# A change to a kernel

A Trainium2 kernel in raw Bass. Each change is traced through the code before it is run; then its result is given, and at the end why.

## The inputs

From the reference program:

~~~python
D_MODEL = 1024
BATCH = 1
SEQ = 256
DEPTH = 2
SB_HEAD_DIM = 64
SB_HEADS = D_MODEL // 128
SB_WIDTH = SB_HEADS * SB_HEAD_DIM
SB_BLOCK = 128
SSM_GROUP = 16
SSM_WIDTH = D_MODEL // 4
SSM_GROUPS = SSM_WIDTH // SSM_GROUP
SSM_STATE = 64
SSM_DT_MIN = 1e-3
SSM_DT_MAX = 1e-1
SSM_MAX_RE = -1e-4
CONV_WIDTH = D_MODEL // 4
CONV_K = 3
N_BRANCH = 3
IN_SIZES = (SB_WIDTH, SB_WIDTH, SB_WIDTH, SSM_WIDTH, CONV_WIDTH, CONV_WIDTH, CONV_WIDTH, N_BRANCH * D_MODEL)
IN_COLS = sum(IN_SIZES)
IN_SPLITS = [sum(IN_SIZES[:i + 1]) for i in range(len(IN_SIZES) - 1)]
FF_DIM = 7 * D_MODEL // 2
N_EXPERTS = 8
TOP_K = 2
N_DENSE = (DEPTH + 1) // 2
N_MOE = DEPTH // 2
EPS = 1e-6
kernel_name = 'hybrid_sb_s5_shortconv_moe_trunk'
~~~

The reference program's inputs, by name, type and shape:

~~~text
x: float32 [1, 256, 1024]
norm_mix: float32 [2, 1024]
w_in: float32 [2, 1024, 5632]
ssm_lambda_re: float32 [2, 16, 64]
ssm_lambda_im: float32 [2, 16, 64]
ssm_log_dt: float32 [2, 16]
ssm_b_re: float32 [2, 16, 64, 16]
ssm_b_im: float32 [2, 16, 64, 16]
ssm_c_re: float32 [2, 16, 16, 64]
ssm_c_im: float32 [2, 16, 16, 64]
ssm_d: float32 [2, 256]
ssm_w_glu: float32 [2, 256, 256]
conv_w: float32 [2, 3, 256]
w_br_a: float32 [2, 512, 1024]
w_br_b: float32 [2, 256, 1024]
w_br_c: float32 [2, 256, 1024]
w_out: float32 [2, 1024, 1024]
norm_ffn: float32 [2, 1024]
dense_w_gate: float32 [1, 1024, 3584]
dense_w_up: float32 [1, 1024, 3584]
dense_w_down: float32 [1, 3584, 1024]
moe_w_router: float32 [1, 1024, 8]
moe_w_gate: float32 [1, 8, 1024, 3584]
moe_w_up: float32 [1, 8, 1024, 3584]
moe_w_down: float32 [1, 8, 3584, 1024]
final_norm: float32 [1024]
~~~

## The kernel

This version passes the check below. Parts that the changes do not touch are left out, as marked.

~~~python
import math
import concourse.bass as bass
from concourse import mybir
from contextlib import ExitStack
def trunk_kernel(nc, x, gain_mix, w_in, lam_re, lam_im, log_dt, b_re, b_im, c_re, c_im, ssm_d, w_glu,
                 conv_w, w_br_a, w_br_b, w_br_c, w_out, gain_ffn, dense_gate, dense_up, dense_down,
                 w_router, moe_gate, moe_up, moe_down, gain_final, out):
    F32 = mybir.dt.float32
    F32R = mybir.dt.float32r
    I32 = mybir.dt.int32
    BF16 = mybir.dt.bfloat16
    ALU = mybir.AluOpType
    ACT = mybir.ActivationFunctionType
    AX = mybir.AxisListType
    P = 128
    L = x.shape[0]
    D = x.shape[1]
    DEPTH = w_in.shape[0]
    KT = D // P
    TT = L // P
    UC = 256
    UW = UC * KT
    DH = 64
    QW = w_br_a.shape[1]
    HEADS = QW // DH
    HB = 4
    NB = HEADS // HB
    CW = w_br_b.shape[1]
    CT = CW // P
    GH = b_re.shape[3]
    SJ = b_re.shape[1] * b_re.shape[2] // P
    FF = dense_gate.shape[2]
    NHC = FF // UC
    FT = UC // P
    NE = w_router.shape[2]
    SLOTS = 96
    ROUNDS = -(-L // SLOTS)
    CAND = ROUNDS * NE
    EPS = 1e-6
    SCALE = DH ** -0.5
    GATE0 = 3 * QW + 4 * CW
    def cols(w, c):
        return w[:, c:c + UC].rearrange("(k p) n -> p k n", p=P)
    def rows(w):
        return w.rearrange("(k p) n -> p k n", p=P)
    GU = D // UC
    MIXER = (["q0", "q1", "k0", "k1", "v0", "v1", "u0", "h0", "b0", "c0"] + [f"gC{n}" for n in range(GU)]
             + ["gA0"] + [f"brA{n}" for n in range(QW // UC)] + [f"gA{n}" for n in range(1, GU)]
             + [f"gB{n}" for n in range(GU)] + [f"wo{n}" for n in range(GU)])
    DENSE = []
# ... lines 51 to 53 left out
    GRP = 32
    NG = SLOTS // GRP
    NSET = 2
    HW = FF // NSET
    CHUNK = HW // 4
    FTILES = HW // P
    HALF_UNITS = 8
    D_UNITS = FTILES // 2
    USED = NSET * (KT + D_UNITS)
    UNROLLED = NE - 1
    assert KT == HALF_UNITS and HALF_UNITS * HW == D_UNITS * UW and NG == 3
    def item_blocks(i):
        return [("gu", 0, i, 0), ("gu", 0, i, 1), ("gu", 1, i, 0), ("gu", 1, i, 1), ("d", 0, i), ("d", 1, i)]
    BLOCKS = item_blocks(0)[:-1]
# ... lines 68 to 71 left out
    LOOP_AT = len(BLOCKS) - 6
    assert LOOP_AT % 2 == 0
    def units_in(kind):
        return HALF_UNITS if kind == "gu" else D_UNITS
    def uses_in(kind):
        return HALF_UNITS // 2 if kind == "gu" else D_UNITS
    def span_of(kind, u):
        size = HW if kind == "gu" else UW
        return u * size, u * size + size
# ... lines 81 to 88 left out
    BLOCK_AT = {b: n for n, b in enumerate(BLOCKS)}
    FULL_STEP = [FULL_AT[LOOP_AT + 4 + h][u] - FULL_AT[LOOP_AT - 2 + h][u] if u < D_UNITS else 2
                 for h in range(2) for u in range(HALF_UNITS)]
    assert USED_AT[LOOP_AT] == UNROLLED * USED
    def used_through(n, u):
        return USED_AT[n] + (u // 2 if BLOCKS[n][0] == "gu" else u) + 1
    def freed_at(n, u):
        lo, hi = span_of(BLOCKS[n][0], u)
        kind = BLOCKS[n - 2][0]
        return max(used_through(n - 2, v) for v in range(units_in(kind))
                   if span_of(kind, v)[0] < hi and lo < span_of(kind, v)[1])
    OUT_COLS = D // 2
    OUT_ROUNDS = [[(0, 0, 0, 0, 0), (0, 0, 1, 0, 1), (0, 0, 2, 0, 2), (0, 1, 2, 0, 3)],
                  [(0, 1, 0, 1, 0), (0, 1, 1, 1, 1), (1, 1, 0, 1, 2), (1, 1, 1, 1, 3)],
                  [(1, 0, 0, 0, 0), (1, 0, 1, 0, 1), (1, 0, 2, 0, 2), (1, 1, 2, 0, 3)]]
    RING = 7
    PARTS = 3
    STREAM = [(0, n) for n in MIXER + DENSE] + [(1, n) for n in MIXER]
    SPLIT = [u for u in STREAM if not u[1].startswith("br")]
    assert STREAM[-RING:] == SPLIT[-RING:] and CW == UC
    S0 = len(SPLIT)
    AHEAD = 3
    GATE_OF = {"A": 0, "B": 1, "C": 2}
    def mixer_source(l, name):
        n = int(name[-1])
        if name[:-1] in ("q", "k", "v"):
            return cols(w_in[l], QW * "qkv".index(name[0]) + UC * n)
        if name[:-1] in ("u", "h", "b", "c"):
            return cols(w_in[l], 3 * QW + CW * "uhbc".index(name[0]))
        if name[0] == "g":
            return cols(w_in[l], GATE0 + GATE_OF[name[1]] * D + UC * n)
        if name[:2] == "br":
            w = {"A": w_br_a, "B": w_br_b, "C": w_br_c}[name[2]]
            return rows(w[l, UC * n:UC * n + UC, :])
        return cols(w_out[l], UC * n)
    def unit_of(kind, t):
        if kind in ("q", "k", "v", "u", "h", "b", "c"):
            return f"{kind}{t}"
        if kind in ("gA", "gB", "gC", "wo") and t % 2 == 0:
            return f"{kind}{t // 2}"
        return None
    STEPS = [("q", 0), ("q", 1), ("k", 0), ("k", 1), ("v", 0), ("v", 1), ("z", 0), ("bbT", 0),
             ("u", 0), ("softplus", 0), ("h", 0), ("b", 0), ("c", 0), ("tail", 0)]
    BU_AFTER = [0, 1, 3, 4, 6, 7, 9, 10]
    YS_AFTER = [3, 4, 6, 7, 9, 10, 12, 13]
# ... lines 134 to 149 left out
    STEPS.append(("glu", 0))
    STEPS += [("gB", t) for t in range(KT)]
    STEPS += [("wo", t) for t in range(KT)]
    GROUPS = [("in", t) for t in range(KT * TT // 4)]
    NOT_WORK = ("z", "softplus", "tail", "attend", "ys", "gelu")
    for l in range(DEPTH):
        GROUPS.append(("rms", l, 0))
        GROUPS += [(l, *s) for s in STEPS if s[0] not in NOT_WORK]
        GROUPS.append(("rms", l, 1))
        if l == 0:
            GROUPS += [("dense", t) for t in range(NHC * FT)]
    GROUPS += [("router", 0), ("tok", 0), ("logits", 0)] + [("tok", t) for t in range(1, 2 * TT)] + [("rank", 0)]
    GROUPS += [("gather0", half) for half in range(2)]
    WB = 3
    assert NE % 2 == 0
    INDEX = {g: n for n, g in enumerate(GROUPS)}
    class Group:
        def __init__(self, key):
            self.n = INDEX[key]
            self.bank = self.n % WB
            self.done = self.n + 1
    XQ = D // 4
    routed = nc.dram_tensor("routed", [CAND * SLOTS, D], F32).ap()
    routed_quarters = routed.rearrange("r (f d) -> (r f) d", d=XQ)
    ctx = ExitStack()
    with ctx:
        def sb(name, shape, dt=F32):
            return ctx.enter_context(nc.sbuf_tensor(name, shape, dt))
        def sem(name):
            return ctx.enter_context(nc.semaphore(name))
        ring = sb("ring", [P, RING, UW])
        with ExitStack() as before_experts:
            br_slot = before_experts.enter_context(nc.sbuf_tensor("br_slot", [P, UW], F32))
            parts = before_experts.enter_context(nc.sbuf_tensor("parts", [P, PARTS, 2, UW], F32R))
# ... lines 184 to 187 left out
        ident = sb("ident", [P, P])
# ... lines 189 to 194 left out
        gains = sb("gains", [P, 2 * DEPTH, KT])
        lam = sb("lam", [P, 2, DEPTH * SJ])
        logdt = sb("logdt", [P, DEPTH * SJ])
        bias = sb("bias", [P, 2])
# ... lines 199 to 210 left out
        ARENA = 16392
        arena = sb("arena", [P, ARENA])
        at = [0]
        def carve(n):
            at[0] += n
            assert at[0] <= ARENA, at[0]
            return arena[:, at[0] - n:at[0]]
# ... lines 218 to 220 left out
        AW = L + P
# ... lines 222 to 234 left out
        MERGED_AT = at[0]
        merged = carve(KT * L).rearrange("p (t n) -> p t n", n=L)
        xnT = merged
        x_in = arena[:, 0:TT * D].rearrange("p (t n) -> p t n", n=D)
        at[0] = 0
        hid = carve(2 * L).rearrange("p (b n) -> p b n", b=2)
        x_parts = [xs[:, q * KT * L:(q + 1) * KT * L].rearrange("p (k n) -> p k n", n=L) for q in range(2)]
        h_parts = hs[:, :].rearrange("p (b q f n) -> p b q f n", b=2, q=2, n=L)
        at[0] = 0
        EW = NG * CHUNK
# ... lines 245 to 272 left out
        XC = CAND - NE
# ... lines 274 to 295 left out
        scaled_pair = attn[:, :, :].rearrange("p h n -> p (h n)")[:, 0:4 * L].rearrange("p (b q n) -> p b q n", b=2, q=2)
        def squares_of(l, part, k):
            if part == 0:
                return xnT[:, k, :]
            if l == DEPTH - 1:
                return late_squares[:, k, :]
            return qT[:, k, :] if k < KT // 2 else v_tiles[:, k - KT // 2, :]
        items = sb("items", [P, CAND + 3], I32)
        places = sb("places", [P, 2, TT], I32)
        quarters = sb("quarters", [P, 2, TT, 4], I32)
        zeros = kT.rearrange("p t n -> p (t n)")
        y_late = hT[:, :, :].rearrange("p k n -> p (k n)").rearrange("p (t n) -> p t n", n=D)
        acc = ctx.enter_context(nc.psum_tensor("acc", [P, 4, 512], F32))
        ssm_y = ctx.enter_context(nc.psum_tensor("ssm_y", [P, CT, L], F32))
        work = ctx.enter_context(nc.psum_tensor("work", [P, WB, 512], F32))
        attn_z = acc[:, :, 0:AW]
# ... lines 312 to 315 left out
        slot_full = [sem(f"slot_full{n}") for n in range(RING)]
        work_done = sem("work_done")
        x_loaded = [sem(f"x_loaded{half}") for half in range(2)]
        params_loaded = sem("params_loaded")
        ssm_loaded = sem("ssm_loaded")
        glu_loaded = sem("glu_loaded")
        wr_loaded = sem("wr_loaded")
        row_loaded = sem("row_loaded")
        consts_made = sem("consts_made")
        h_ready = sem("h_ready")
        sum_ready = sem("sum_ready")
        sq_ready = sem("sq_ready")
        rstd_ready = sem("rstd_ready")
        xn_ready = sem("xn_ready")
        q_ready = sem("q_ready")
        k_ready = sem("k_ready")
        v_ready = sem("v_ready")
        z_done = sem("z_done")
        log_ready = sem("log_ready")
# ... lines 335 to 367 left out
        hi_ready = sem("hi_ready")
        lo_ready = sem("lo_ready")
# ... lines 370 to 372 left out
        xs_hi_ready = sem("xs_hi_ready")
        xs_ready = sem("xs_ready")
# ... lines 375 to 412 left out
        rms_read = sem("rms_read")
# ... lines 414 to 427 left out
        DENSE_TILES = NHC * FT
        IN_BANKS = KT * TT // 4
        H_MIXED = [IN_BANKS, IN_BANKS + KT + 4]
        GATES = ["C", "A", "B"]
        def gate_number(l, branch, t):
            return (l * len(GATES) + GATES.index(branch)) * KT + t
# ... lines 434 to 452 left out
            if kind[0] == "g" and kind[1:] in GATES:
                return gate_used, gate_number(l, kind[1], t) + 1
            return {"q": (q_ready, 2 * l + t + 1), "k": (k_ready, 2 * l + t + 1), "v": (v_ready, 2 * l + t + 1),
                    "bbT": (bbT_ready, l + 1), "u": (u_ready, l + 1), "h": (h_conv_ready, l + 1),
                    "b": (b_conv_ready, l + 1), "c": (conv_u_ready, l + 1), "bu": (bu_read, l * SJ + t + 1),
                    "glu": (glu_ready, l + 1), "wo": (h_ready, H_MIXED[l] + t + 1)}[kind]
        PARAMS = 2 + 2 + 2 * DEPTH + 2
        HALF = KT // 2
        def unit_view(flat, name):
            n = D if name[0] == "D" or name[:2] == "br" else UC
            return flat.rearrange("p (k n) -> p k n", n=n)
        def moe_view(n, u):
            kind = BLOCKS[n][0]
            lo, hi = span_of(kind, u)
            flat = halves[n % 2][:, lo:hi]
            return flat.rearrange("p (k n) -> p k n", n=D) if kind == "d" else flat
        def used_up(l, name):
            n = int(name[-1]) if name[0] not in "GUD" else int(name[1:])
            if name[0] == "D":
                return down_done, n + 1
            if name[0] == "G":
                return half_done, n + 1
            if name[0] == "U":
                return work_done, Group(("dense", n * FT + FT - 1)).done
            if name[:2] in ("gA", "gB", "gC", "wo"):
                return work_done, Group((l, name[:2], 2 * n + 1)).done
            return work_done, Group((l, name[0], n)).done
        class Splitter:
            def __init__(self, split):
                self.split, self.next = split, 0
            def upto(self, l, name):
                while self.next < min(SPLIT.index((l, name)) + AHEAD, S0):
                    self.split(self.next)
                    self.next += 1
            def upto_first(self, n):
                while self.next < n:
                    self.split(self.next)
                    self.next += 1
        @block.sync
        def _(sp):
            for half in range(2):
                dh = slice(half * D // 2, (half + 1) * D // 2)
                sp.dma_start(x_in[:, :, dh], x[:, dh].rearrange("(t p) d -> p t d", p=P))\
                    .then_inc(x_loaded[half], 16)
            for n, (l, name) in enumerate(STREAM):
                if n == 1:
                    sp.wait_ge(params_loaded, 16 * PARAMS)
                if name in ("gC0", "gB0"):
                    if name == "gB0":
                        sp.wait_ge(work_done, Group((l, "gC", KT - 1)).done)
                    elif l:
                        sp.wait_ge(work_done, Group((l - 1, "gB", KT - 1)).done)
                    w = w_br_c[l] if name == "gC0" else w_br_b[l]
                    sp.dma_start(unit_view(br_slot[:, :], "br"), rows(w)).then_inc(br_full, 16)
                if n >= RING:
                    old_l, old = STREAM[n - RING]
                    if old[:2] == "br":
                        sp.wait_ge(work_done, Group((old_l, "g" + old[2], KT - 1)).done)
                    else:
                        sp.wait_ge(lo_ready, SPLIT.index((old_l, old)) + 1)
                if name[0] in "GUD":
                    c = int(name[1:])
                    src = {"G": dense_gate, "U": dense_up, "D": dense_down}[name[0]][0]
                    src = rows(src[UC * c:UC * c + UC, :]) if name[0] == "D" else cols(src, UC * c)
                else:
                    src = mixer_source(l, name)
                sp.dma_start(unit_view(ring[:, n % RING, :], name), src).then_inc(slot_full[n % RING], 16)
            def load_unit(n, u, e, first_item=False):
                kind, which = BLOCKS[n][:2]
# ... lines 522 to 534 left out
            def load_rows(i, c):
                if not isinstance(i, int) or i > 1:
                    sp.wait_ge(xe_ready, i - 1)
                else:
                    sp.wait_ge(routed_stored, 16 * 2 * TT * 4)
                blocks = routed_quarters.rearrange("(c p g) n -> c p (g n)", p=P, g=NG)
                block = (blocks[c:c + 1, :, :] if isinstance(c, int) else blocks[bass.ds(c, 1), :, :])
                sp.dma_start(x_rows, block.rearrange("a p n -> (a p) n")).then_inc(x_rows_loaded, 16)
            def store_rows(i, c):
                sp.wait_ge(y_high, i + 1)
                sp.wait_ge(y_low, i + 1)
                block = (routed[c * SLOTS:c * SLOTS + SLOTS, :] if isinstance(c, int) else
                         routed.rearrange("(c s) d -> c s d", s=SLOTS)[bass.ds(c, 1), :, :]
                         .rearrange("a s d -> (a s) d"))
                sp.dma_start(block, y_out[0:SLOTS, :]).then_inc(y_stored, 16)
            def load_block(n, e, waited=0, shift=0):
                for u in range(units_in(BLOCKS[n][0])):
                    if freed_at(n, u) > waited:
                        waited = freed_at(n, u)
                        sp.wait_ge(unit_used, shift + waited)
                    load_unit(n, u, e, BLOCKS[n][2] == 0)
                return waited
            for u in range(HALF_UNITS):
                lo, hi = span_of("gu", u)
                behind = max(m for m in range(RING)
                             if (len(STREAM) + m) % RING in range(lo // UW, (hi - 1) // UW + 1))
                sp.wait_ge(lo_ready, S0 + behind - RING + 1)
                load_unit(0, u, 0, True)
            sp.wait_ge(work_done, Group((DEPTH - 1, "gB", KT - 1)).done)
            sp.wait_ge(work_done, Group((DEPTH - 1, "wo", KT - 1)).done)
            for u in range(HALF_UNITS):
# ... lines 566 to 601 left out
        def _(pe):
            def begin(g):
                if g.n >= WB:
                    pe.wait_ge(*reader(GROUPS[g.n - WB]))
                return work[:, g.bank, :]
            def weights(l, name):
                s = SPLIT.index((l, name))
                pe.wait_ge(lo_ready, s + 1)
                return [unit_view(parts[:, s % PARTS, q, :], name) for q in range(2)]
            def raw_weights(l, name):
                n = STREAM.index((l, name))
                pe.wait_ge(slot_full[n % RING], 16 * (n // RING + 1))
                return unit_view(ring[:, n % RING, :], name)
            def three(a, b, ia, ib):
                return [(a[x][ia], b[y][ib]) for x, y in ((0, 0), (0, 1), (1, 0))]
            def x_tile(k, tokens=slice(0, L)):
                return (slice(0, P), k, tokens)
            def await_x(event, k):
                pe.wait_ge(xs_ready, event * KT + k + 1)
            def accumulate(out_ap, pairs, start=True, stop=True, shared=False):
                for n, (a, b) in enumerate(pairs):
                    last = nc.tensor.matmul(out_ap, a, b, start=start and n == 0,
                                            stop=stop and n == len(pairs) - 1, skip_group_check=shared)
                return last
            def sum_squares(l, part):
                g = Group(("rms", l, part))
                bank = begin(g)
                if (l, part) == (DEPTH - 1, 1):
                    pe.wait_ge(sum_ready, DEPTH * (KT - 1))
                    for t in range(TT):
                        last = nc.tensor.matmul(bank[:, t:t + 1], rstd[:, t * P:t * P + P], neg_ones[:, 0:1],
                                                start=True, stop=True)
                    last.then_inc(work_done, 1)
                    return
                if part == 1:
                    pe.wait_ge(sum_ready, (l + 1) * (KT - 1))
                    nc.tensor.matmul(bank[:, 0:L], neg_ones[:, :], rstd[:, :], start=True, stop=True)\
                        .then_inc(work_done, 1)
                    return
                for k in range(KT):
                    pe.wait_ge(sq_ready, (2 * l + part) * KT + k + 1)
                    last = nc.tensor.matmul(bank[:, 0:L], neg_ones[:, :], xnT[:, k, :], start=k == 0,
                                            stop=k == KT - 1)
                last.then_inc(work_done, 1)
            pe.wait_ge(consts_made, 4)
            for t in range(KT * TT // 4):
                if t % (IN_BANKS // 2) == 0:
                    pe.wait_ge(x_loaded[t // (IN_BANKS // 2)], 16)
                g = Group(("in", t))
                bank = begin(g)
                for q in range(4):
                    k, tt = (4 * t + q) // TT, (4 * t + q) % TT
                    last = nc.tensor.transpose(bank[:, q * P:q * P + P], x_in[:, tt, k * P:k * P + P],
                                               ident[:, :])
                last.then_inc(work_done, 1)
            for l in range(DEPTH):
                sum_squares(l, 0)
                for kind, t in STEPS:
                    if kind in ("gelu", "softplus") or (l, kind, t) == (0, "wo", KT - 1):
                        continue
                    g = None if kind in NOT_WORK else Group((l, kind, t))
                    if (kind, t) == ("gB", KT - 1):
                        bank = last_banks[1]
                    elif (kind, t) == ("wo", 1):
                        continue
                    else:
                        bank = None if g is None else begin(g)
                    if kind in ("q", "k", "u", "h", "b", "c"):
                        w = weights(l, f"{kind}{t}")
                        for k in range(KT):
                            if kind == "q" and t == 0:
                                await_x(3 * l, k)
                            for q in range(2):
                                pairs = three(w, x_parts, x_tile(k, slice(q * P, q * P + P)), x_tile(k))
                                last = accumulate(bank[:, q * L:q * L + L], pairs, start=k == 0 and q == 0,
                                                  stop=k == KT - 1, shared=True)
                        last.then_inc(work_done, 1)
# ... lines 679 to 751 left out
                        def gate_product(to, t):
                            w = weights(l, f"{kind}{t // 2}")
                            tile = slice((t % 2) * P, (t % 2) * P + P)
                            pairs = []
                            for k in range(KT):
                                pairs += three(w, x_parts, x_tile(k, tile), x_tile(k))
                            return accumulate(to[:, 0:L], pairs)
# ... lines 759 to 816 left out
                def dense_down_product(c):
                    w = weights(0, f"D{c}")
                    pe.wait_ge(hid_split, (c + 1) * FT)
                    for f in range(FT):
                        for n in range(KT):
                            pairs = three(w, [h_parts[:, c % 2, q, f, :] for q in range(2)],
                                          (slice(0, P), f, slice(n * P, n * P + P)), slice(0, P))
                            last = accumulate(acc[:, n // 2, (n % 2) * L:(n % 2) * L + L], pairs,
                                              start=c == 0 and f == 0 and n % 2 == 0,
                                              stop=c == NHC - 1 and f == FT - 1, shared=True)
                    last.then_inc(down_done, 1)
# ... lines 828 to 854 left out
            def score(k):
                pe.wait_ge(hg_ready, k + 1)
                return nc.tensor.matmul(router[0:NE, 0:L], wr[:, k, :], h_gained[:, k, :], start=k == 0,
                                        stop=k == KT - 1)
            def turn_tokens(t):
                bank = begin(Group(("tok", t)))
                for q in range(4):
                    last = nc.tensor.transpose(bank[:, q * P:q * P + P],
                                               h_gained[:, t % 2 * 4 + q, t // 2 * P:t // 2 * P + P], ident[:, :])
                last.then_inc(work_done, 1)
            def turn_residual(t):
                for q in range(4):
                    last = nc.tensor.transpose(acc[:, t, q * P:q * P + P],
                                               hT[:, t % 2 * 4 + q, t // 2 * P:t // 2 * P + P], ident[:, :])
                last.then_inc(h_turned, 1)
# ... lines 870 to 893 left out
            def gather_half(half):
                bank = begin(Group(("gather0", half)))
                for q in range(HALF):
                    d = (half * HALF + q) * P
                    last = accumulate(bank[:, q * SLOTS:q * SLOTS + SLOTS],
                                      [(xn_tok[:, t, d:d + P], pick[:, t, 0:SLOTS]) for t in range(TT)])
                last.then_inc(work_done, 1)
# ... lines 901 to 904 left out
            def unit(n, u, i):
                sem_no = n % 2 * HALF_UNITS + u
                if isinstance(i, int):
                    pe.wait_ge(moe_full[sem_no], 16 * FULL_AT[n][u])
                else:
                    pe.wait_ge(moe_full[sem_no], i * (16 * FULL_STEP[sem_no])
                               + 16 * (FULL_AT[n][u] - UNROLLED * FULL_STEP[sem_no]))
                return moe_view(n, u)
            def block_of(kind, which, i, part):
                key = (kind, which, i if isinstance(i, int) else UNROLLED)
                return BLOCK_AT[key + (part,) if kind == "gu" else key]
# ... lines 916 to 991 left out
        def _(act):
            chain = [0]
            def link(ins):
                chain[0] += 1
                ins.then_inc(act_chain, 1)
                act.wait_ge(act_chain, chain[0])
            def arrived(g):
                act.wait_ge(work_done, g.done)
                return work[:, g.bank, :]
            act.dma_start(lam[:, 0, :], lam_re.rearrange("p l j -> p (l j)")).then_inc(params_loaded, 16)
            act.dma_start(lam[:, 1, :], lam_im.rearrange("p l j -> p (l j)")).then_inc(params_loaded, 16)
            for par in range(2):
                src = log_dt[par:par + 1].rearrange("q l j -> q (l j)").to_broadcast([P // 2, DEPTH * SJ])
                act.dma_start(logdt[par * (P // 2):par * (P // 2) + P // 2, :], src).then_inc(params_loaded, 16)
            for l in range(DEPTH):
                act.dma_start(gains[:, 2 * l, :], gain_mix[l]).then_inc(params_loaded, 16)
                act.dma_start(gains[:, 2 * l + 1, :], gain_ffn[l]).then_inc(params_loaded, 16)
            act.dma_start(dskip[:, :, :], ssm_d).then_inc(params_loaded, 16)
            act.dma_start(convw[:, :, :, :], conv_w).then_inc(params_loaded, 16)
            act.dma_start(wr[:, :, :], rows(w_router[0])).then_inc(wr_loaded, 16)
            def split(s):
                n = STREAM.index(SPLIT[s])
                act.wait_ge(slot_full[n % RING], 16 * (n // RING + 1))
                if s >= PARTS:
                    act.wait_ge(*used_up(*SPLIT[s - PARTS]))
                nc.scalar.activation(parts[:, s % PARTS, 0, :], ring[:, n % RING, :], ACT.Copy)\
                    .then_inc(hi_ready, 1)
            splits = Splitter(split)
            def x_high(src, source, value):
                for k in range(KT):
                    act.wait_ge(source, value(k))
                    nc.scalar.activation(x_parts[0][:, k, :], src[:, k, :], ACT.Copy).then_inc(xs_hi_ready, 1)
            def square(l, part, k):
                if part == 1:
                    act.wait_ge(h_ready, H_MIXED[l] + k + 1)
                else:
                    act.wait_ge(h_ready, H_MIXED[l] - 4 + k // 2 + 1)
                nc.scalar.activation(squares_of(l, part, k), hT[:, k, :], ACT.Square).then_inc(sq_ready, 1)
            def dense_x_high(k):
                act.wait_ge(xn_ready, KT + k + 1)
                if k < KT - 1:
                    act.wait_ge(x_spent, k + 1)
                else:
                    act.wait_ge(work_done, Group((0, "wo", KT - 1)).done)
                nc.scalar.activation(x_parts[0][:, k, :], xnT[:, k, :], ACT.Copy).then_inc(xs_hi_ready, 1)
            def root_mean_square(l, part):
                bank = arrived(Group(("rms", l, part)))
                by_token = (l, part) == (DEPTH - 1, 1)
                dst, n = (token_rstd, TT) if by_token else (rstd[:, :], L)
                nc.scalar.activation(dst, bank[:, 0:n], ACT.Ln, bias=bias[:, 0:1], scale=-1.0 / D)\
                    .then_inc(rms_read, 1)
                act.wait_ge(rms_read, 2 * l + part + 1)
                nc.scalar.activation(dst, dst, ACT.Exp, scale=-0.5).then_inc(rstd_ready, 1)
            act.wait_ge(consts_made, 4)
            act.preload_act_table_set("natural_log_exp_and_others")
            for k in range(KT):
                square(0, 0, k)
            splits.upto_first(1)
            root_mean_square(0, 0)
            x_high(xnT, xn_ready, lambda k: k + 1)
            splits.upto_first(AHEAD)
            act.wait_ge(params_loaded, 16 * PARAMS)
            nc.scalar.activation(dt, logdt[:, :], ACT.Exp).then_inc(dt_ready, 1)
            act.wait_ge(angle_ready, 1)
            nc.scalar.activation(mag, decay, ACT.Exp).then_inc(sincos_ready, 1)
            nc.scalar.activation(sin1, reduced, ACT.Sin).then_inc(sincos_ready, 1)
            nc.scalar.activation(cos1, upright, ACT.Sin).then_inc(sincos_ready, 1)
            act.preload_act_table_set("natural_log_exp_and_others")
            for l in range(DEPTH):
                if l:
                    for k in range(KT):
                        square(l, 0, k)
                    root_mean_square(l, 0)
                    x_high(xnT, xn_ready, lambda k: 2 * l * KT + k + 1)
                for kind, t in STEPS:
                    if (kind, t) == ("wo", 0):
                        x_high(merged, merged_ready, lambda k: l * KT + k + 1)
                    if unit_of(kind, t) is not None:
                        splits.upto(l, unit_of(kind, t))
                    if kind == "q":
                        bank = arrived(Group((l, kind, t)))
                        nc.scalar.activation(qT[:, 2 * t:2 * t + 2, :].rearrange("p t n -> p (t n)"), bank[:, :],
                                             ACT.Copy, scale=SCALE).then_inc(q_ready, 1)
                    elif kind in ("h", "b"):
                        bank = arrived(Group((l, kind, t)))
# ... lines 1077 to 1090 left out
                    elif kind == "tail":
                        act.wait_ge(tail_done, 2 * l + t + 1)
                        nc.scalar.activation(attn[:, :, :], attn_z, ACT.Exp).then_inc(w_ready, 1)
                    elif kind == "gelu":
                        for a in range(CT):
# ... lines 1096 to 1129 left out
                    def hidden_high(n):
                        c, f = n // FT, n % FT
                        act.wait_ge(hid_ready, n + 1)
                        if c >= 2:
                            act.wait_ge(down_done, c - 1)
                        nc.scalar.activation(h_parts[:, c % 2, 0, f, :], hid[:, n % 2, :], ACT.Copy)\
                            .then_inc(hid_hi_ready, 1)
# ... lines 1137 to 1165 left out
            def keep_residual(n, t):
                act.wait_ge(h_turned, n + 1)
                nc.scalar.activation(h_tok[:, t // 2, (t % 2) * 512:(t % 2) * 512 + 512], acc[:, t, :], ACT.Copy)\
                    .then_inc(h_tok_ready, 1)
            for n, t in ((0, 2), (1, 3)):
                keep_residual(n, t)
            def move_half(g):
                bank = arrived(g)
                nc.scalar.activation(xe[:, 0:HALF, 0:SLOTS],
                                     bank[:, 0:HALF * SLOTS].rearrange("p (t n) -> p t n", n=SLOTS),
                                     ACT.Copy).then_inc(xe_act, 1)
            move_half(Group(("gather0", 0)))
            def silu_gates(which, i):
                n = BLOCK_AT["gu", which, i if isinstance(i, int) else UNROLLED, 1]
                done = USED_AT[n] + uses_in("gu")
                if isinstance(i, int):
                    act.wait_ge(unit_used, done)
                else:
                    act.wait_ge(unit_used, i * USED + (done - UNROLLED * USED))
                if not isinstance(i, int) or i or which:
                    act.wait_ge(erow_ready, i * (NG * NSET) + NG * which)
                for g in range(NG):
                    nc.scalar.activation(esilu[:, g, :], gate_banks[g][:, 0:CHUNK], ACT.Silu).then_inc(silu_set, 1)
            def rows_high(i):
# ... lines 1190 to 1195 left out
                if not isinstance(i, int) or i:
                    act.wait_ge(y_stored, i * 16)
                    act.wait_ge(y_low, i)
                nc.scalar.activation(y_out[0:SLOTS, 0:OUT_COLS], acc[0:SLOTS, 0, :], ACT.Copy).then_inc(y_left, 1)
                nc.scalar.activation(y_odd[0:2 * GRP, :], acc[2 * GRP:P, 1, :], ACT.Copy).then_inc(y_moved, 1)
                nc.scalar.activation(y_out[2 * GRP:SLOTS, OUT_COLS:D], acc[SLOTS:P, 0, :], ACT.Copy).then_inc(y_high, 1)
            act.preload_act_table(ACT.Silu)
            for i in range(UNROLLED):
# ... lines 1204 to 1218 left out
            for half in range(2):
                lo = half * OUT_COLS
                for t in range(TT):
                    act.wait_ge(h_summed, half * TT + t + 1)
                    nc.scalar.activation(xn_tok[:, t, lo:lo + OUT_COLS], h_tok[:, t, lo:lo + OUT_COLS], ACT.Square,
                                         accum_out=sumsq[:, t, half:half + 1]).then_inc(square_halves, 1)
                    act.wait_ge(square_halves, half * TT + t + 1)
                    if half == 0:
                        link(nc.scalar.activation(first_half[:, t:t + 1], sumsq[:, t, 0:1], ACT.Identity,
# ... lines 1228 to 1234 left out
        def _(dve):
            chain = [0]
            def link(ins):
                chain[0] += 1
                ins.then_inc(dve_chain, 1)
                dve.wait_ge(dve_chain, chain[0])
            def arrived(g):
                dve.wait_ge(work_done, g.done)
                return work[:, g.bank, :]
            tt, ts, stt = nc.vector.tensor_tensor, nc.vector.tensor_scalar, nc.vector.scalar_tensor_tensor
            for t in range(IN_BANKS):
                bank = arrived(Group(("in", t)))
                nc.vector.tensor_copy(hT[:, 2 * t:2 * t + 2, :].rearrange("p t n -> p (t n)"), bank[:, :])\
                    .then_inc(h_ready, 1)
            def split(s):
                n = STREAM.index(SPLIT[s])
                dve.wait_ge(hi_ready, s + 1)
                tt(parts[:, s % PARTS, 1, :], ring[:, n % RING, :], parts[:, s % PARTS, 0, :].bitcast(F32),
                   ALU.subtract).then_inc(lo_ready, 1)
            splits = Splitter(split)
            def x_rest(event, src, k):
                dve.wait_ge(xs_hi_ready, event * KT + k + 1)
                tt(x_parts[1][:, k, :], src[:, k, :], x_parts[0][:, k, :].bitcast(F32), ALU.subtract)\
                    .then_inc(xs_ready, 1)
            def normalise(l, part):
                n = 2 * l + part
                dve.wait_ge(rstd_ready, n + 1)
                if n == 0:
                    dve.wait_ge(params_loaded, 16 * PARAMS)
                for k in range(KT + 1):
                    if k < KT:
                        stt(xnT[:, k, :], hT[:, k, :], gains[:, n, k:k + 1], rstd[:, :], ALU.mult, ALU.mult)\
                            .then_inc(xn_ready, 1)
                    if k and n < 2 * DEPTH - 1:
                        x_rest(3 * l + 2 * part, xnT, k - 1)
            splits.upto_first(1)
            normalise(0, 0)
            splits.upto_first(AHEAD)
            dve.wait_ge(dt_ready, 1)
            link(ts(lr, lam[:, 0, :], -1e-4, None, ALU.min))
            link(tt(decay, lr, dt, ALU.mult))
            link(tt(angle, lam[:, 1, :], dt, ALU.mult))
            magic = 1.5 * 2.0 ** 23
            link(ts(turns, angle, 1.0 / (2 * math.pi), magic, ALU.mult, ALU.add))
            link(ts(turns, turns, -magic, None, ALU.add))
# ... lines 1280 to 1299 left out
            link(tt(f_re, f_re, den, ALU.mult))
            link(tt(f_im, tmp2, lr, ALU.mult))
            link(tt(tmp1, nr, li, ALU.mult))
            link(tt(f_im, f_im, tmp1, ALU.subtract))
            tt(f_im, f_im, den, ALU.mult).then_inc(f_ready, 1)
            def add_square(l, k):
                dve.wait_ge(sq_ready, (2 * l + 1) * KT + k + 1)
                if k >= 2:
                    dve.wait_ge(sum_ready, l * (KT - 1) + k - 1)
                tt(rstd[:, :], squares_of(l, 1, 0) if k == 1 else rstd[:, :], squares_of(l, 1, k), ALU.add)\
                    .then_inc(sum_ready, 1)
            def turn_table(n):
                pc, ps, p2, p3, p4 = [power[:, q, :] for q in range(5)]
                old, new = slice(0, n), slice(n, 2 * n)
                js = slice(0, SJ)
                J = js.stop
# ... lines 1316 to 1338 left out
            TABLE_AT = [(("v", 0), 4), (("v", 1), 8), (("v", 1), 16), (("v", 1), 32), (("h", 0), 64),
# ... lines 1340 to 1457 left out
                    def hidden_rest(n):
                        c, f = n // FT, n % FT
                        dve.wait_ge(hid_hi_ready, n + 1)
                        tt(h_parts[:, c % 2, 1, f, :], hid[:, n % 2, :], h_parts[:, c % 2, 0, f, :].bitcast(F32),
                           ALU.subtract).then_inc(hid_split, 1)
# ... lines 1463 to 1549 left out
            def move_half(g):
                bank = arrived(g)
                nc.vector.tensor_copy(xe[:, HALF:KT, 0:SLOTS],
                                      bank[:, 0:HALF * SLOTS].rearrange("p (t n) -> p t n", n=SLOTS))\
                    .then_inc(xe_dve, 1)
# ... lines 1555 to 1593 left out
            def hidden(which, i):
                if not isinstance(i, int) or i or which:
                    dve.wait_ge(eh_ready, i * NSET + which)
                for g in range(NG):
                    dve.wait_ge(silu_set, i * (NG * NSET) + (NG * which + g + 1))
                    tt(erow[:, g * CHUNK:(g + 1) * CHUNK], esilu[:, g, :], up_banks[g][:, 0:CHUNK], ALU.mult)\
                        .then_inc(erow_ready, 1)
                dve.wait_ge(erow_ready, i * (NG * NSET) + NG * (which + 1))
                nc.vector.transpose(eh[:, which, :, :].rearrange("p f (g n) -> p f g n", g=NG),
                                    erow[:, :].rearrange("p (g i f) -> p f g i", g=NG, f=FTILES)).then_inc(eh_ready, 1)
            def turn_rows(i, first_slot):
                dve.wait_ge(x_rows_loaded, i * 16)
                nc.vector.transpose(xe[:, :, first_slot:first_slot + SLOTS].rearrange("p f (g n) -> p f g n", g=NG),
                                    x_rows[:, :].rearrange("p (g i f) -> p f g i", g=NG, f=KT)).then_inc(xe_ready, 1)
            def rows_low(i):
                dve.wait_ge(y_moved, i + 1)
                if not isinstance(i, int) or i:
                    dve.wait_ge(y_stored, i * 16)
                tt(y_out[0:2 * GRP, OUT_COLS:D], y_odd[0:2 * GRP, :], acc[0:2 * GRP, 1, :], ALU.add)\
                    .then_inc(y_low, 1)
# ... lines 1614 to 1644 left out
            def link(ins):
                chain[0] += 1
                ins.then_inc(pool_chain, 1)
                pool.wait_ge(pool_chain, chain[0])
# ... lines 1649 to 1666 left out
            def mask(ready, number, masked):
                pool.wait_ge(ready, number)
                for lo in (0, L):
                    blk = attn[:, :, lo:lo + P]
                    last = nc.gpsimd.affine_select(out=blk, in_=blk, compare_op=ALU.is_gt, fill=0.0,
                                                   base=0, pattern=[[0, HB], [1, P]],
                                                   channel_multiplier=-1)
                    if lo == 0:
                        link(last)
                last.then_inc(masked, 1)
# ... lines 1677 to 1792 left out
_NAMES = ["x", "norm_mix", "w_in", "ssm_lambda_re", "ssm_lambda_im", "ssm_log_dt", "ssm_b_re", "ssm_b_im",
# ... lines 1794 to 1813 left out
def kernel(**inputs):
# ... lines 1815 to 1820 left out
    for name, a in _lay_out(inputs).items():
        arrays[f"in_{name}"] = a
        args.append(nc.dram_tensor(f"in_{name}", a.shape, _mybir.dt.from_np(a.dtype), kind="ExternalInput").ap())
    shape = arrays["in_x"].shape
    out = nc.dram_tensor("out", shape, _mybir.dt.from_np(_np.dtype("float32")), kind="ExternalOutput").ap()
# ... lines 1826 to 1829 left out
~~~

## The check

Each version is built for the chip and then run in the instruction-level simulator with its race detector on. The run must end, and the outputs must be finite and agree with the reference within bounds. A version can fail by a data race, a semaphore race, a deadlock, NaN or inf, wrong values, a read of memory that it has not written, or a refusal by the build. The simulator fills memory that was never written with NaN and refuses most reads of bytes that still belong to an earlier tile.

## Change 1, to the kernel above

~~~diff
--- before.py
+++ after.py
@@ -153,7 +153,8 @@
     GROUPS = [("in", t) for t in range(KT * TT // 4)]
     NOT_WORK = ("z", "softplus", "tail", "attend", "ys", "gelu")
     for l in range(DEPTH):
-        GROUPS.append(("rms", l, 0))
+        if l:
+            GROUPS.append(("rms", l, 0))
         GROUPS += [(l, *s) for s in STEPS if s[0] not in NOT_WORK]
         GROUPS.append(("rms", l, 1))
         if l == 0:
@@ -302,6 +303,8 @@
             return qT[:, k, :] if k < KT // 2 else v_tiles[:, k - KT // 2, :]
         items = sb("items", [P, CAND + 3], I32)
         places = sb("places", [P, 2, TT], I32)
+        first_stat = sb("first_stat", [P, 3, TT])
+        first_rows = arena[:, MERGED_AT:MERGED_AT + TT * D].rearrange("p (t n) -> p t n", n=D)
         quarters = sb("quarters", [P, 2, TT, 4], I32)
         zeros = kT.rearrange("p t n -> p (t n)")
         y_late = hT[:, :, :].rearrange("p k n -> p (k n)").rearrange("p (t n) -> p t n", n=D)
@@ -325,6 +328,13 @@
         h_ready = sem("h_ready")
         sum_ready = sem("sum_ready")
         sq_ready = sem("sq_ready")
+        first_squared = sem("first_squared")
+        first_sums = sem("first_sums")
+        first_scaled = sem("first_scaled")
+        first_turned = sem("first_turned")
+        first_hi = sem("first_hi")
+        first_lo = sem("first_lo")
+        gains_loaded = sem("gains_loaded")
         rstd_ready = sem("rstd_ready")
         xn_ready = sem("xn_ready")
         q_ready = sem("q_ready")
@@ -456,7 +466,8 @@
                     "bbT": (bbT_ready, l + 1), "u": (u_ready, l + 1), "h": (h_conv_ready, l + 1),
                     "b": (b_conv_ready, l + 1), "c": (conv_u_ready, l + 1), "bu": (bu_read, l * SJ + t + 1),
                     "glu": (glu_ready, l + 1), "wo": (h_ready, H_MIXED[l] + t + 1)}[kind]
-        PARAMS = 2 + 2 + 2 * DEPTH + 2
+        SQUARES_BEFORE = {(l, part): (2 * l + part - 1) * KT for l in range(DEPTH) for part in range(2)}
+        PARAMS = 2 + 2 + 2
         HALF = KT // 2
         def unit_view(flat, name):
             n = D if name[0] == "D" or name[:2] == "br" else UC
@@ -495,8 +506,6 @@
                 sp.dma_start(x_in[:, :, dh], x[:, dh].rearrange("(t p) d -> p t d", p=P))\
                     .then_inc(x_loaded[half], 16)
             for n, (l, name) in enumerate(STREAM):
-                if n == 1:
-                    sp.wait_ge(params_loaded, 16 * PARAMS)
                 if name in ("gC0", "gB0"):
                     if name == "gB0":
                         sp.wait_ge(work_done, Group((l, "gC", KT - 1)).done)
@@ -639,7 +648,7 @@
                         .then_inc(work_done, 1)
                     return
                 for k in range(KT):
-                    pe.wait_ge(sq_ready, (2 * l + part) * KT + k + 1)
+                    pe.wait_ge(sq_ready, SQUARES_BEFORE[l, part] + k + 1)
                     last = nc.tensor.matmul(bank[:, 0:L], neg_ones[:, :], xnT[:, k, :], start=k == 0,
                                             stop=k == KT - 1)
                 last.then_inc(work_done, 1)
@@ -654,8 +663,16 @@
                     last = nc.tensor.transpose(bank[:, q * P:q * P + P], x_in[:, tt, k * P:k * P + P],
                                                ident[:, :])
                 last.then_inc(work_done, 1)
+            pe.wait_ge(first_scaled, TT)
+            for b in range(KT // 2):
+                for q in range(4):
+                    k, tt = 2 * b + q // TT, q % TT
+                    last = nc.tensor.transpose(acc[:, b, q * P:q * P + P], first_rows[:, tt, k * P:k * P + P],
+                                               ident[:, :])
+                last.then_inc(first_turned, 1)
             for l in range(DEPTH):
-                sum_squares(l, 0)
+                if l:
+                    sum_squares(l, 0)
                 for kind, t in STEPS:
                     if kind in ("gelu", "softplus") or (l, kind, t) == (0, "wo", KT - 1):
                         continue
@@ -667,8 +684,14 @@
                     else:
                         bank = None if g is None else begin(g)
                     if kind in ("q", "k", "u", "h", "b", "c"):
-                        w = weights(l, f"{kind}{t}")
+                        if (l, kind, t) == (0, "q", 0):
+                            pe.wait_ge(first_lo, 1)
+                            w = [unit_view(parts[:, 0, q, :], "q0") for q in range(2)]
+                        else:
+                            w = weights(l, f"{kind}{t}")
                         for k in range(KT):
+                            if (l, kind, t, k) == (0, "q", 0, KT // 2):
+                                w = weights(0, "q0")
                             if kind == "q" and t == 0:
                                 await_x(3 * l, k)
                             for q in range(2):
@@ -998,14 +1021,31 @@
             def arrived(g):
                 act.wait_ge(work_done, g.done)
                 return work[:, g.bank, :]
+            act.preload_act_table_set("natural_log_exp_and_others")
+            for l in range(DEPTH):
+                act.dma_start(gains[:, 2 * l, :], gain_mix[l]).then_inc(gains_loaded, 16)
+                act.dma_start(gains[:, 2 * l + 1, :], gain_ffn[l]).then_inc(gains_loaded, 16)
+            for half in range(2):
+                act.wait_ge(x_loaded[half], 16)
+                for t in range(TT):
+                    dh = slice(half * D // 2, (half + 1) * D // 2)
+                    last = nc.scalar.activation(first_rows[:, t, dh], x_in[:, t, dh], ACT.Square,
+                                                accum_out=first_stat[:, half, t:t + 1])
+            last.then_inc(first_squared, 1)
+            act.wait_ge(consts_made, 4)
+            act.wait_ge(first_sums, 1)
+            nc.scalar.activation(first_stat[:, 2, :], first_stat[:, 2, :], ACT.Ln, bias=bias[:, 0:1], scale=1.0 / D)\
+                .then_inc(rms_read, 1)
+            act.wait_ge(rms_read, 1)
+            nc.scalar.activation(first_stat[:, 2, :], first_stat[:, 2, :], ACT.Exp, scale=-0.5).then_inc(rstd_ready, 1)
+            act.wait_ge(rstd_ready, 1)
+            nc.scalar.activation(first_rows[:, 0, :], x_in[:, 0, :], ACT.Copy, scale=first_stat[:, 2, 0:1])\
+                .then_inc(first_scaled, 1)
             act.dma_start(lam[:, 0, :], lam_re.rearrange("p l j -> p (l j)")).then_inc(params_loaded, 16)
             act.dma_start(lam[:, 1, :], lam_im.rearrange("p l j -> p (l j)")).then_inc(params_loaded, 16)
             for par in range(2):
                 src = log_dt[par:par + 1].rearrange("q l j -> q (l j)").to_broadcast([P // 2, DEPTH * SJ])
                 act.dma_start(logdt[par * (P // 2):par * (P // 2) + P // 2, :], src).then_inc(params_loaded, 16)
-            for l in range(DEPTH):
-                act.dma_start(gains[:, 2 * l, :], gain_mix[l]).then_inc(params_loaded, 16)
-                act.dma_start(gains[:, 2 * l + 1, :], gain_ffn[l]).then_inc(params_loaded, 16)
             act.dma_start(dskip[:, :, :], ssm_d).then_inc(params_loaded, 16)
             act.dma_start(convw[:, :, :, :], conv_w).then_inc(params_loaded, 16)
             act.dma_start(wr[:, :, :], rows(w_router[0])).then_inc(wr_loaded, 16)
@@ -1028,7 +1068,7 @@
                     act.wait_ge(h_ready, H_MIXED[l] - 4 + k // 2 + 1)
                 nc.scalar.activation(squares_of(l, part, k), hT[:, k, :], ACT.Square).then_inc(sq_ready, 1)
             def dense_x_high(k):
-                act.wait_ge(xn_ready, KT + k + 1)
+                act.wait_ge(xn_ready, k + 1)
                 if k < KT - 1:
                     act.wait_ge(x_spent, k + 1)
                 else:
@@ -1042,13 +1082,18 @@
                     .then_inc(rms_read, 1)
                 act.wait_ge(rms_read, 2 * l + part + 1)
                 nc.scalar.activation(dst, dst, ACT.Exp, scale=-0.5).then_inc(rstd_ready, 1)
-            act.wait_ge(consts_made, 4)
-            act.preload_act_table_set("natural_log_exp_and_others")
-            for k in range(KT):
-                square(0, 0, k)
-            splits.upto_first(1)
-            root_mean_square(0, 0)
-            x_high(xnT, xn_ready, lambda k: k + 1)
+            def first_high(ks):
+                for k in ks:
+                    act.wait_ge(first_turned, k // 2 + 1)
+                    nc.scalar.activation(x_parts[0][:, k, :], acc[:, k // 2, (k % 2) * L:(k % 2) * L + L], ACT.Copy,
+                                         scale=gains[:, 0, k:k + 1]).then_inc(xs_hi_ready, 1)
+            act.wait_ge(slot_full[0], 16)
+            nc.scalar.activation(parts[:, 0, 0, 0:UW // 2], ring[:, 0, 0:UW // 2], ACT.Copy).then_inc(first_hi, 1)
+            act.wait_ge(gains_loaded, 16 * 2 * DEPTH)
+            first_high(range(HALF))
+            nc.scalar.activation(parts[:, 0, 0, UW // 2:UW], ring[:, 0, UW // 2:UW], ACT.Copy).then_inc(hi_ready, 1)
+            splits.next = 1
+            first_high(range(HALF, KT))
             splits.upto_first(AHEAD)
             act.wait_ge(params_loaded, 16 * PARAMS)
             nc.scalar.activation(dt, logdt[:, :], ACT.Exp).then_inc(dt_ready, 1)
@@ -1062,7 +1107,7 @@
                     for k in range(KT):
                         square(l, 0, k)
                     root_mean_square(l, 0)
-                    x_high(xnT, xn_ready, lambda k: 2 * l * KT + k + 1)
+                    x_high(xnT, xn_ready, lambda k: (2 * l - 1) * KT + k + 1)
                 for kind, t in STEPS:
                     if (kind, t) == ("wo", 0):
                         x_high(merged, merged_ready, lambda k: l * KT + k + 1)
@@ -1246,6 +1291,11 @@
                 bank = arrived(Group(("in", t)))
                 nc.vector.tensor_copy(hT[:, 2 * t:2 * t + 2, :].rearrange("p t n -> p (t n)"), bank[:, :])\
                     .then_inc(h_ready, 1)
+                if t == IN_BANKS - 2:
+                    dve.wait_ge(first_squared, 1)
+                    tt(first_stat[:, 2, :], first_stat[:, 0, :], first_stat[:, 1, :], ALU.add).then_inc(first_sums, 1)
+            dve.wait_ge(rstd_ready, 1)
+            ts(first_rows[:, 1, :], x_in[:, 1, :], first_stat[:, 2, 1:2], None, ALU.mult).then_inc(first_scaled, 1)
             def split(s):
                 n = STREAM.index(SPLIT[s])
                 dve.wait_ge(hi_ready, s + 1)
@@ -1259,17 +1309,29 @@
             def normalise(l, part):
                 n = 2 * l + part
                 dve.wait_ge(rstd_ready, n + 1)
-                if n == 0:
-                    dve.wait_ge(params_loaded, 16 * PARAMS)
                 for k in range(KT + 1):
                     if k < KT:
                         stt(xnT[:, k, :], hT[:, k, :], gains[:, n, k:k + 1], rstd[:, :], ALU.mult, ALU.mult)\
                             .then_inc(xn_ready, 1)
                     if k and n < 2 * DEPTH - 1:
                         x_rest(3 * l + 2 * part, xnT, k - 1)
-            splits.upto_first(1)
-            normalise(0, 0)
+            def first_rest(ks):
+                for k in ks:
+                    dve.wait_ge(xs_hi_ready, k + 1)
+                    stt(x_parts[1][:, k, :], acc[:, k // 2, (k % 2) * L:(k % 2) * L + L], gains[:, 0, k:k + 1],
+                        x_parts[0][:, k, :].bitcast(F32), ALU.mult, ALU.subtract).then_inc(xs_ready, 1)
+            dve.wait_ge(first_hi, 1)
+            tt(parts[:, 0, 1, 0:UW // 2], ring[:, 0, 0:UW // 2], parts[:, 0, 0, 0:UW // 2].bitcast(F32),
+               ALU.subtract).then_inc(first_lo, 1)
+            dve.wait_ge(gains_loaded, 16 * 2 * DEPTH)
+            first_rest(range(HALF))
+            dve.wait_ge(hi_ready, 1)
+            tt(parts[:, 0, 1, UW // 2:UW], ring[:, 0, UW // 2:UW], parts[:, 0, 0, UW // 2:UW].bitcast(F32),
+               ALU.subtract).then_inc(lo_ready, 1)
+            splits.next = 1
+            first_rest(range(HALF, KT))
             splits.upto_first(AHEAD)
+            dve.wait_ge(params_loaded, 16 * PARAMS)
             dve.wait_ge(dt_ready, 1)
             link(ts(lr, lam[:, 0, :], -1e-4, None, ALU.min))
             link(tt(decay, lr, dt, ALU.mult))
@@ -1303,7 +1365,7 @@
             link(tt(f_im, f_im, tmp1, ALU.subtract))
             tt(f_im, f_im, den, ALU.mult).then_inc(f_ready, 1)
             def add_square(l, k):
-                dve.wait_ge(sq_ready, (2 * l + 1) * KT + k + 1)
+                dve.wait_ge(sq_ready, SQUARES_BEFORE[l, 1] + k + 1)
                 if k >= 2:
                     dve.wait_ge(sum_ready, l * (KT - 1) + k - 1)
                 tt(rstd[:, :], squares_of(l, 1, 0) if k == 1 else rstd[:, :], squares_of(l, 1, k), ALU.add)\
~~~

### Trace

1. The hunks, in order.
   - GROUPS loses ("rms",0,0), so later work-bank indices fall by one.
   - `first_stat` [P,3,TT] and `first_rows` (a view at MERGED_AT) are added.
   - Seven semaphores are added.
   - `SQUARES_BEFORE` is added; PARAMS goes from 10 to 6.
   - SP drops its n == 1 wait on `params_loaded`.
   - PE: the `sq_ready` number changes, row transposes go into acc[:,0..3], and q0 takes weight halves.
   - ACT: gains DMAs move to `gains_loaded`; squares, Ln, Exp and a row scale come early; `xn_ready` numbers change; `first_high` is added.
   - DVE: the sum, row 1 scale, `first_rest`, the hand-made split 0, a moved `params_loaded` wait and the `add_square` number.

2. Work banks. IN_BANKS = 8*2/4 = 4, so ("in",0..3) keep n = 0..3 and q0 becomes n = 4, bank 1. `begin` waits on reader(GROUPS[1]). q1 is n = 5 and waits for group 2. Every later group moves by exactly one, so each distance of WB = 3 is kept and `g.done = n+1` matches PE's increments, because `if l: sum_squares(l, 0)` drops the same increment. `reader` is partly left out. The count it would need for rms is checked next.

3. `rms_read` and `rstd_ready`. The new Ln raises `rms_read` to 1 and the new Exp raises `rstd_ready` to 1. Then (0,1) waits for `2*l+part+1` = 2, and (1,0) for 3. The early statistics replace the removed increments one for one.

4. `sq_ready`. Layer 0 part 0 no longer increments. SQUARES_BEFORE gives (0,1) = 0, (1,0) = 8, (1,1) = 16. The increments are 8 for (0,1), then 8 for (1,0), then (1,1). The first wait is 1, the last of (1,0) is 16. They agree.

5. `xn_ready`. Layer 0, part 1 now makes 1..8 and normalise(1,0) 9..16. `dense_x_high` waits k+1; layer 1 waits (2-1)*8+k+1 = 9..16. They agree. `xs_hi_ready` and `xs_ready` still get eight each for event 0, so x_rest events 1, 2 and 3 keep their numbers.

6. Parameters. The remaining increments are lam 2, logdt 2, dskip 1, convw 1: six of 16, equal to PARAMS. gains has four DMAs, and both engines wait for `16 * 2 * DEPTH` = 64, the full sum. No partial value is waited on. DVE waits for `params_loaded` before `link(ts(lr, ...` reads lam. Any Pool reader of gains is left out.

7. Statistics. The Squares write all four quarters of `first_rows` and four `first_stat` columns after both `x_loaded` waits. Only the last has then_inc. Does that cover the earlier three? The Trainium skill gives ScalarE a strict FIFO queue and says that engine-attached updates fire on completion; the kept code also lets store_rows read the y_left half on the later `y_high`. DVE at t = 2 waits `first_squared` and adds; ACT waits `first_sums`, then Ln, a wait on `rms_read`, then Exp, a wait on `rstd_ready`. Each read-after-write has its own wait. bias is covered by `consts_made` 4. mean = sum/D + EPS, and exp(-0.5 ln) gives the reciprocal root.

8. Row scaling. ACT overwrites `first_rows[:,0,:]` and DVE `first_rows[:,1,:]`, both after `rstd_ready` 1, hence after all Squares. Each adds one to `first_scaled`, and PE waits for TT = 2, which needs both.

9. Does `first_rows` overlap x_in, arena columns 0..2047? MERGED_AT is left out. The old square(0,0,0) wrote xnT = merged after the first "in" copy, while PE still had x_in tiles to transpose, so the passing layout keeps the two apart. The size TT*D = 2048 equals KT*L.

10. Does a later writer hit x_in, which is now read longer? ACT's dt, and DVE's lr after it, follow first_high, which follows `first_turned`, which follows both scalings. Early Pool writes lie in lines left out.

11. Transposes to acc. For b = 0, q = 0..3: k = 0,0,1,1 and tt = 0,1,0,1, columns 0,128,256,384. `first_high` k = 1 reads 256..511 of bank 0, which is k = 1 over 256 tokens. For b = 3, k = 6,7. Each bank is 512 fp32 = 2 KiB. `first_turned` comes per bank, and PE's next write goes to another bank. The next acc use, z, follows q0, whose await_x(0,7) needs xs_ready 8; the last DVE read is then done, and ACT's reads precede it through `xs_hi_ready`.

12. ACT and DVE on one bank. After xs_hi_ready 1, DVE may read bank 0 for k = 0 while ACT reads bank 0 for k = 1. Nothing orders this pair. The Trainium skill states that reads by ScalarE and VectorE on one bank and quadrant collide too. Do they meet? ACT issues k = 0..3 in a row, while DVE after `first_hi` first runs a 1024-column subtract. By the skill's formulas, that is about 1.1 us at one element per cycle, against roughly 0.36 us per ACT read. ACT is then likely near bank 1's end when DVE begins bank 0. DVE reaches bank 1 while ACT copies the other ring half. The second half repeats this, with DVE's subtract ahead of k = 4. So timing tends to separate them, though no semaphore does. The bytes of the pair are disjoint columns and both only read, so no data hazard exists. It stays an open risk of a bank conflict.

13. Split 0 by halves. UW = 2048, so 1024 columns are k = 0..3. PE waits `first_lo` 1, runs k = 0..3, then at k = 4 waits through `weights(0,"q0")` for `lo_ready` 1. ACT raises `hi_ready` once and DVE `lo_ready` once; `splits.next = 1` keeps s+1 right. SP's reuse of slot 0 waits for `lo_ready` 1, after every read of both halves.

14. Deadlock. ACT needs x, the DVE sum, constants and PE's transposes; PE's "in" groups need DVE copies; DVE's t = 2 pause needs only ACT squares. After that PE waits on first_scaled, then on DVE halves, which wait on ACT only. No cycle appears.

15. Operands. stt takes one PSUM input, one SBUF input and a [P,1] fp32 scalar. The outputs are F32R parts, as x_rest writes. ACT Copy takes a [P,1] scale, a pointer operand that the Trainium skill allows. `first_stat` grows SBUF by 24 bytes.

16. Weighing. All counts agree and the data chains close. The riskiest new access is the pair of acc reads in step 12: unordered, but read against read on disjoint columns and spaced by DVE's half subtract. The next is Pool's unseen early arena use. The riskiest write, `first_rows`, is closed by `pe.wait_ge(first_scaled, TT)`. The forecast is a pass, with a bank conflict as the leading alternative.

Verdict before the run: it passes the check (chance of passing: 66 in 100).

### Result

The version failed with a data race.

~~~text
PsumBankConflict: PSUM bank conflict (core 0): DVE READ(acc) and the earlier Activation READ(acc) both use PSUM bank 0, partitions 0-31, and nothing orders them: the earlier instruction is Activation instruction #21 and engine DVE is only synchronized with Activation instructions through #20.
Prior Instruction I-11645 : ACT Activation wait:S[first_turned]>=1 out=[dt.float32r@xs_set+256:[[4096, 128], [1, 256]]] in=[dt.float32@acc_set+256:[[2048, 128], [1, 256]], 0, dt.float32@gains_set+1:[[32, 128], [1, 1]], 0] func=ActivationFunctionType.Copy  update:S[xs_hi_ready]++1
Current Instruction I-12672 : DVE TensorScalarPtr wait:S[xs_hi_ready]>=1 out=[dt.float32r@xs_set+2048:[[4096, 128], [1, 256]]] in=[dt.float32@acc_set:[[2048, 128], [1, 256]], dt.float32@gains_set:[[32, 128], [1, 1]], dt.float32@xs_set:[[4096, 128], [1, 256]]] op0=AluOpType.mult reverse0=False op1=AluOpType.subtract reverse1=False apply_transpose=False is_tensor_scalar_addr=False is_scalar_tensor_tensor=True is_tensor_tensor_scan=False negate_second_output=False  update:S[xs_ready]++1
~~~

## Trying a fix

Step 12 found it: Activation #21 is k = 1, reading acc+256; the DVE read at acc+0 is k = 0, whose `xs_hi_ready` >= 1 covers only #20. DVE must wait for both ACT reads of its bank; ACT waiting for DVE instead would serialise the pair needlessly.

~~~diff
--- before.py
+++ after.py
@@ -1318,5 +1318,5 @@
             def first_rest(ks):
                 for k in ks:
-                    dve.wait_ge(xs_hi_ready, k + 1)
+                    dve.wait_ge(xs_hi_ready, k // 2 * 2 + 2)
                     stt(x_parts[1][:, k, :], acc[:, k // 2, (k % 2) * L:(k % 2) * L + L], gains[:, 0, k:k + 1],
                         x_parts[0][:, k, :].bitcast(F32), ALU.mult, ALU.subtract).then_inc(xs_ready, 1)
~~~

The waits become 2, 2, 4, 4, 6, 6, 8, 8, so both ACT reads of a bank precede either DVE read, and ACT's next reads lie in other banks. ACT reaches 4 and then 8 without waiting on `first_rest`, so no cycle forms, and no increment or space changes. What remains is a hidden fault: early Pool use of the arena, or a left-out wait on `xn_ready` or `sq_ready` with an old number. A pass is likelier. Chance of passing: 83 in 100.

The patched version passed the check.

The run confirms that the conflict is gone and that no left-out wait or early Pool access made this check fail; the patched version was not run on a chip. The patch cures the fault in all four banks by real order. It gives up only the overlap of DVE's even-k read with ACT's odd-k read of the same bank; the rest of the change stands. The rule asks only for some order: `first_high` waiting for `xs_ready` >= k before each odd k would meet it too.

## Why change 1 failed

The deciding rule is the one that step 12 takes from the Trainium skill: ScalarE and VectorE may not use one bank and quadrant at once, reads included, and overlapping reads raise `PSUM_COLLISION` and can return wrong data. A run on a chip can go wrong when the two overlap; whether they overlap here was not measured. Before the change, `x_high` and `x_rest` read `xnT` in SBUF, so a wait per tile was enough.

The trace in hindsight. Step 12 found the exact pair and wrote "Nothing orders this pair", then left it as "an open risk" because "timing tends to separate them" and "no data hazard exists". That weighing treats the check as if it needed an actual overlap or shared bytes. The timing estimate is itself unsupported: in `first_high` each ACT read first waits for `first_turned`, while DVE's half subtract waits only for `first_hi`, so the subtract may be over before ACT's first read. The check is a race detector, and the rule goes by bank and quadrant, disjoint columns included; the missing order alone was enough. `dve.wait_ge(xs_hi_ready, k + 1)` beside `acc[:, k // 2, ...]` shows it before any run. Step 16 then named the pair the riskiest new access, yet still forecast a pass, with a bank conflict only as "the leading alternative".

Step 12's "The second half repeats this" leaves unsaid that the same order is missing in every bank: k = 0, 2, 4 and 6 wait for 1, 3, 5 and 7. The message reports only the first. Step 4's first wait is 2, not 1: `sum_ready` counts KT - 1 per layer, so `add_square` starts at k = 1; the counts still agree. Step 7 puts all the Squares after both `x_loaded` waits, but those of half 0 follow only `x_loaded[0]`, which covers the half that they read. Step 15's operand check did not settle the bank question. Step 11's ordering of the later acc use rests on all eight `xs_ready` increments and holds.

To carry over. When two different engines access one PSUM bank and quadrant, reads included, each access of one must be ordered against each access of the other, whichever goes first. A wait that covers only the tile consumed may leave a neighbour in the same bank unordered; estimated timing and disjoint columns do not order them.
